# A change to a kernel

A Trainium2 kernel in Tile. Each change is traced through the code before it is run; then its result is given, and at the end why.

## The inputs

From the reference program:

~~~python
D_MODEL = 1024
BATCH = 1
SEQ = 256
DEPTH = 1
N_MIXERS = 4
NORM_EPS = 1e-6
NEG_INF = -1e30
F32 = jnp.float32
MOBA_HEADS = 16
MOBA_HEAD_DIM = D_MODEL // MOBA_HEADS
MOBA_BLOCK = 256
MOBA_TOPK = 3
MOBA_Q_CHUNK = 16
RWKV_HEAD_DIM = 64
RWKV_HEADS = D_MODEL // RWKV_HEAD_DIM
RWKV_DECAY_LORA = 64
RWKV_AAA_LORA = 64
RWKV_GATE_LORA = 160
RWKV_GN_EPS = 64e-5
RWKV_N_MIX = 6
SSD_D_INNER = 2 * D_MODEL
SSD_HEAD_DIM = 64
SSD_HEADS = SSD_D_INNER // SSD_HEAD_DIM
SSD_GROUPS = 4
SSD_STATE = 128
SSD_CONV = 4
SSD_CHUNK = 128
SSD_CONV_DIM = SSD_D_INNER + 2 * SSD_GROUPS * SSD_STATE
SSD_IN_DIM = SSD_D_INNER + SSD_CONV_DIM + SSD_HEADS
SSD_NORM_EPS = 1e-5
CONF_KERNEL = 31
CONF_LN_EPS = 1e-5
D_FF = 2816
FFN_CONV = 3
HEAD_DIM = 64
N_SB_HEADS = 8
N_FOX_HEADS = 8
SB_WIDTH = N_SB_HEADS * HEAD_DIM
FOX_WIDTH = N_FOX_HEADS * HEAD_DIM
MIX_WIDTH = SB_WIDTH + FOX_WIDTH
IN_WIDTH = 3 * SB_WIDTH + 3 * FOX_WIDTH + N_FOX_HEADS
BLOCK_Q = 128
N_MOD = 9
EPS = 1e-6
def setup_inputs(seed=0):
    out = dict(first_inputs(seed))
    for name, value in second_inputs(seed + 1).items():
        if name != "x":
            out[name + "_2"] = value
    return out
def setup_inputs(seed=0):
    import zlib
    import numpy as np
    out = dict(_drawn_inputs(seed))
    spreads = {}
    factors = {'norm_mix': 6.647,
     'norm_ffn': 3.605,
     'ffn_conv_b': 6.878,
     'b_mod_2': 3.667,
     'g_ffn1_2': 6.365,
     'g_mix_2': 4.587,
     'g_q_2': 8.0,
     'g_k_2': 8.0,
     'g_ffn2_2': 7.975}
    for name, (base, spread) in spreads.items():
        noise = np.random.default_rng([zlib.crc32(name.encode()), seed]).standard_normal(out[name].shape)
        drawn = base * np.exp(spread * noise) if base else spread * noise
        out[name] = jnp.asarray(drawn.astype(out[name].dtype))
    for name, factor in factors.items():
        out[name] = (out[name] * factor).astype(out[name].dtype)
    return out
~~~

## The kernel

This version passes the check below.

~~~python
from contextlib import ExitStack
import numpy as np
import concourse.bass as bass
import concourse.tile as tile
from concourse import mybir
from concourse.masks import make_identity
from concourse._compat import with_exitstack
F32 = mybir.dt.float32
F32R = mybir.dt.float32r
AF = mybir.ActivationFunctionType
ALU = mybir.AluOpType
AX = mybir.AxisListType
P = 128
T = 256
D = 1024
KT = D // P
NJ = 2816 // P
NPAIR = 8
PC = 1024
EPS = 1e-6
BIG = float(2.0**100)
def _stream():
    s = []
    for w in ("a", "b"):
        for p in range(NPAIR):
            s += [(w, "q", p), (w, "k", p)]
            if p == 2:
                s += [(w, "v", i) for i in range(4)]
            if p == V1_AFTER[w]:
                s += [(w, "v", i) for i in range(4, 8)]
        s += [(w, "o", p) for p in range(NPAIR)]
        for f in ("0", "1") if w == "a" else ("2",):
            for j in range(NJ):
                s += [(f, "g", j), (f, "u", j)]
                if j >= LAG:
                    s.append((f, "d", j - LAG))
            s += [(f, "d", j) for j in range(NJ - LAG, NJ)]
    return s
LAG = 3
V1_AFTER = {"a": 5, "b": 2}
PIECES = _stream()
NPIECES = len(PIECES)
PER_LOAD = 2
LOAD_AHEAD = 6
SPLIT_AHEAD = 4
SPLIT_DELAY = 100
SB_FOX = [0, 4, 1, 5, 2, 6, 3, 7]
VEC = {}
_off = 0
for _n, _w in (("nm", 8), ("nf", 8), ("nfin", 8), ("g1", 8), ("gm", 8), ("g2", 8), ("bmod", 72),
               ("gq", 4), ("gk", 4), ("cw0", 44), ("cw1", 44), ("cw2", 44), ("cb", 44), ("bf", 1)):
    VEC[_n] = (_off, _w)
    _off += _w
NVEC = _off
@with_exitstack
def block_kernel(ctx: ExitStack, tc: tile.TileContext, xT, vec, crep, wstream, wf, wmod, out):
    nc = tc.nc
    act, dve, pool, pe = nc.scalar, nc.vector, nc.gpsimd, nc.tensor
    const = ctx.enter_context(tc.tile_pool(name="const", bufs=1))
    work = ctx.enter_context(tc.tile_pool(name="work", bufs=2))
    wpool = ctx.enter_context(tc.tile_pool(name="wpool", bufs=3))
    psum = ctx.enter_context(tc.tile_pool(name="psum", bufs=2, space=bass.MemoryType.PSUM))
    uid = [0]
    def nm(s):
        uid[0] += 1
        return f"{s}_{uid[0]}"
    def ctile(shape, name, dt=F32):
        return const.tile(shape, dt, tag=name, name=name)
    def small(tag, shape, bufs=2):
        return work.tile(shape, F32, tag=tag, name=nm(tag), bufs=bufs)
    def dense_bank():
        return psum.tile([P, 512], F32, tag="dense", name=nm("dense"), bufs=2)
    def side_bank():
        return psum.tile([P, 512], F32, tag="side", name=nm("side"), bufs=2)
    def acc_bank(i):
        return psum.tile([P, 512], F32, tag=f"acc{i}", name=nm("acc"), bufs=1)
    def wt(n=512):
        return work.tile([P, 512], F32, tag="w", name=nm("w"), bufs=7)[:, 0:n]
    def pt(n=384):
        return work.tile([P, 384], F32R, tag="pt", name=nm("pt"), bufs=8)[:, 0:n]
    def f32(ap):
        return ap.bitcast(F32)
    def mm(o, lhsT, rhs, start=False, stop=False):
        tc.keep_in_program_order(pe.matmul(o, lhsT, rhs, start=start, stop=stop, skip_group_check=True))
    def mm3(o, sh, sl, mh, ml, start=False, stop=False):
        mm(o, sh, mh, start=start)
        mm(o, sh, ml)
        mm(o, sl, mh, stop=stop)
    def transpose(o, i):
        n = i.shape[0]
        tc.keep_in_program_order(pe.transpose(o, i, ident[0:n, 0:n]))
    side = []
    def later(n, fn):
        side.append([n, fn])
    def step(n):
        for t in side:
            t[0] -= n
        while True:
            due = [t for t in side if t[0] <= 0]
            if not due:
                return
            side.remove(due[0])
            due[0][1]()
    def hurry():
        step(max(1, min(t[0] for t in side)))
    vecs = ctile([P, NVEC], "vecs")
    nc.sync.dma_start(vecs, vec)
    x = ctile([P, KT, T], "x")
    nc.sync.dma_start(x[:, 0:4], xT[:, 0:4])
    def vcol(name, i=0, n=1):
        o = VEC[name][0] + i
        return vecs[:, o : o + n]
    index_of = {pc: i for i, pc in enumerate(PIECES)}
    raw, hi, lo = {}, {}, {}
    state = {"loaded": 0, "split": 0}
    def load_to(i):
        while state["loaded"] <= min(i, NPIECES - 1):
            n = state["loaded"]
            k = min(PER_LOAD, NPIECES - n)
            t = wpool.tile([P, PER_LOAD * PC], F32, tag="w32", name=nm("w32"), bufs=4)
            nc.sync.dma_start(t[:, : k * PC], wstream[:, n * PC : (n + k) * PC])
            for i_ in range(k):
                raw[PIECES[n + i_]] = t[:, i_ * PC : (i_ + 1) * PC]
            state["loaded"] += k
    def split_to(i):
        while state["split"] <= min(i, NPIECES - 1):
            pc = PIECES[state["split"]]
            load_to(state["split"])
            pr = tc.cur_priority
            tc.cur_priority = pr + SPLIT_DELAY
            h = wpool.tile([P, PC], F32R, tag="wh", name=nm("wh"), bufs=6)
            l = wpool.tile([P, PC], F32R, tag="wl", name=nm("wl"), bufs=6)
            act.copy(h, raw[pc])
            dve.tensor_tensor(out=l, in0=raw[pc], in1=f32(h), op=ALU.subtract)
            tc.cur_priority = pr
            hi[pc], lo[pc] = h, l
            state["split"] += 1
    def weights(pc):
        i = index_of[pc]
        load_to(i + LOAD_AHEAD)
        split_to(i + SPLIT_AHEAD)
        return hi[pc], lo[pc]
    load_to(1)
    nc.sync.dma_start(x[:, 4:8], xT[:, 4:8])
    load_to(3)
    wfs = ctile([P, KT, 8], "wfs")
    act.dma_start(wfs, wf)
    def big(tag, dt):
        return const.tile([P, 1536], dt, tag=tag, name=nm(tag), bufs=1)
    vh, vl = [None, None], [None, None]
    def v_alloc():
        for i in range(2):
            for lst, tag in ((vh, "va" if i == 0 else "vb"), (vl, "vc" if i == 0 else "vd")):
                lst[i] = big(tag, F32R).rearrange("p (t a f) -> p t a f", t=2, a=4)
                pool.memset(f32(lst[i][:, :, :, 64:128]), 0.0)
    ident = ctile([P, P], "ident")
    make_identity(nc, ident)
    identr = ctile([P, P], "identr", F32R)
    dve.tensor_copy(identr, ident)
    ones = ctile([P, P], "ones")
    pool.memset(ones, 1.0)
    mhalf = ctile([P, 8], "mhalf")
    pool.memset(mhalf, -0.5)
    cmask = ctile([P, T], "cmask")
    pool.memset(cmask, 0.0)
    pool.affine_select(out=cmask[:, P:T], in_=cmask[:, P:T], compare_op=ALU.is_ge,
                       fill=BIG, base=0, pattern=[[-1, P]], channel_multiplier=1)
    tmp = wt(P)
    pool.memset(tmp, 0.0)
    pool.affine_select(out=tmp, in_=tmp, compare_op=ALU.is_gt,
                       fill=-BIG, base=0, pattern=[[1, P]], channel_multiplier=-1)
    smask = ctile([P, P], "smask", F32R)
    dve.tensor_copy(smask, tmp)
    tmp2 = wt(T)
    pool.memset(tmp2, -1.0)
    pool.affine_select(out=tmp2[:, 0:P], in_=tmp2[:, 0:P], compare_op=ALU.is_ge,
                       fill=0.0, base=0, pattern=[[-1, P]], channel_multiplier=1)
    ntri = ctile([P, T], "ntri", F32R)
    dve.tensor_copy(ntri, tmp2)
    ctri = ctile([P, P], "ctri")
    pool.memset(ctri, 1.0)
    pool.affine_select(out=ctri, in_=ctri, compare_op=ALU.is_ge,
                       fill=0.0, base=0, pattern=[[1, P]], channel_multiplier=-1)
    hsel = ctile([P, 2], "hsel")
    pool.memset(hsel, 1.0)
    pool.affine_select(out=hsel[:, 0:1], in_=hsel[:, 0:1], compare_op=ALU.is_ge,
                       fill=0.0, base=63, pattern=[[0, 1]], channel_multiplier=-1)
    pool.affine_select(out=hsel[:, 1:2], in_=hsel[:, 1:2], compare_op=ALU.is_ge,
                       fill=0.0, base=-64, pattern=[[0, 1]], channel_multiplier=1)
    tmp3 = wt(8)
    pool.memset(tmp3, 0.0)
    for b in (0, -32):
        pool.affine_select(out=tmp3, in_=tmp3, compare_op=ALU.not_equal, fill=1.0, base=b,
                           pattern=[[-1, 8]], channel_multiplier=1)
    fsel = ctile([P, 8], "fsel", F32R)
    dve.tensor_copy(fsel, tmp3)
    ftr = ctile([P, T], "ftr", F32R)
    pool.memset(f32(ftr), 0.0)
    lf40 = ctile([P, 2, 40], "lf40")
    pool.memset(lf40, 0.0)
    gf2 = ctile([P, KT, 2], "gf2")
    pool.memset(gf2[:, :, 0], 1.0)
    pool.tensor_tensor(out=gf2[:, :, 1], in0=vcol("nfin", 0, 8), in1=vcol("nfin", 0, 8), op=ALU.mult)
    hh = ctile([P, KT, T + 2], "hh", F32R)
    hl = ctile([P, KT, T + 2], "hl", F32R)
    osto = ctile([P, 2, NPAIR, T], "osto", F32R)
    modacc = ctile([P, 72], "modacc")
    mod = ctile([P, 72], "mod")
    cst = {}
    mstate = {"loaded": 0, "done": 0}
    def mod_start(limit):
        mstate["limit"] = limit
        cst["c"] = big("vd", F32)[:, 0:D]
        act.dma_start(cst["c"], crep)
        act.activation(cst["c"], cst["c"], AF.Silu)
    def mod_load(to):
        while mstate["loaded"] < min(to, mstate["limit"]):
            i = mstate["loaded"]
            raw[("m", i)] = big(("va", "vb", "vc")[i % 3], F32)[:, 0:D]
            nc.sync.dma_start(raw[("m", i)], wmod[:, i])
            mstate["loaded"] += 1
    def mod_steps(j, j0, j1, total):
        if not j0 <= j <= j1:
            return
        n = j1 - j0 + 1
        for _ in range((j - j0 + 1) * total // n - (j - j0) * total // n):
            i = mstate["done"]
            mod_load(i + 3)
            tc.keep_in_program_order(
                dve.scalar_tensor_tensor(out=raw[("m", i)], in0=raw[("m", i)], scalar=1.0, in1=cst["c"],
                                         op0=ALU.mult, op1=ALU.mult, accum_out=modacc[:, i : i + 1]))
            mstate["done"] += 1
    def mod_vectors(s, gname):
        o = 24 * s
        dve.tensor_tensor(out=mod[:, o : o + 16], in0=modacc[:, o : o + 16],
                          in1=vcol("bmod", o, 16), op=ALU.add)
        a = ctile([P, 8], f"ga{s}")
        dve.scalar_tensor_tensor(out=a, in0=mod[:, o + 8 : o + 16], scalar=1.0, in1=vcol(gname, 0, 8),
                                 op0=ALU.add, op1=ALU.mult)
        return a, mod[:, o : o + 8]
    def mod_gate(s, f):
        o = 24 * s + 16
        dve.tensor_tensor(out=mod[:, o : o + 8], in0=modacc[:, o : o + 8],
                          in1=vcol("bmod", o, 8), op=ALU.add)
        g = ctile([P, 8], f"gate{s}")
        dve.tensor_scalar(g, mod[:, o : o + 8], 1.0, f, op0=ALU.add, op1=ALU.mult)
        return g
    def rstd(s):
        u = small("nu", [P, 2])
        dve.tensor_scalar(u, s, 1.0 / D, EPS, op0=ALU.mult, op1=ALU.add)
        r = small("nr", [P, 2])
        pool.tensor_tensor(out=r, in0=u, in1=mhalf[:, 0:2], op=ALU.pow)
        return r
    def spread_start(rs):
        dg = wt(T).rearrange("p (i q) -> p i q", i=2)
        for i in range(2):
            dve.tensor_scalar(dg[:, i], ones, rs[:, i : i + 1], None, op0=ALU.mult)
        return dg
    def spread_end(dg):
        r = side_bank()
        for i in range(2):
            transpose(r[:, i * P : (i + 1) * P], dg[:, i])
        row = small("row", [P, T])
        act.copy(row, r[:, 0:T])
        return row
    def raw_tile(k, g):
        act.activation(hh[:, k, 0:T], x[:, k], AF.Copy, scale=g[:, k : k + 1])
        dve.scalar_tensor_tensor(out=hl[:, k, 0:T], in0=x[:, k], scalar=g[:, k : k + 1],
                                 in1=f32(hh[:, k, 0:T]), op0=ALU.mult, op1=ALU.subtract)
    def apply_norm(row, g, shift):
        for k in range(KT):
            t = wt(T)
            dve.scalar_tensor_tensor(out=t, in0=x[:, k], scalar=g[:, k : k + 1], in1=row,
                                     op0=ALU.mult, op1=ALU.mult)
            if shift is None:
                act.copy(hh[:, k, 0:T], t)
                dve.tensor_tensor(out=hl[:, k, 0:T], in0=t, in1=f32(hh[:, k, 0:T]), op=ALU.subtract)
            else:
                act.activation(hh[:, k, 0:T], t, AF.Identity, bias=shift[:, k : k + 1])
                dve.scalar_tensor_tensor(out=hl[:, k, 0:T], in0=t, scalar=shift[:, k : k + 1],
                                         in1=f32(hh[:, k, 0:T]), op0=ALU.add, op1=ALU.subtract)
    def begin(g, shift, units, final_g=None):
        n = T if shift is None else T + 2
        if shift is not None:
            for i in range(2):
                act.copy(hh[:, :, T + i], shift)
                dve.tensor_tensor(out=hl[:, :, T + i], in0=shift, in1=f32(hh[:, :, T + i]), op=ALU.subtract)
        sb = side_bank()
        rows_, sq = [], []
        if final_g is None:
            total = wt(T)
            act.activation(total, x[:, 0], AF.Square)
            for k in range(1, KT):
                q = wt(T)
                act.activation(q, x[:, k], AF.Square)
                pool.tensor_tensor(out=total, in0=total, in1=q, op=ALU.add)
        def tiny(k):
            q = wt(T)
            act.activation(q, x[:, k], AF.Square)
            sq.append(q)
        def sums():
            if final_g is None:
                for i in range(2):
                    mm(sb[:, i : i + 1], total[:, i * P : (i + 1) * P], ones[:, 0:1], start=(i == 0), stop=True)
                dg = spread_start(rstd(sb[:, 0:2]))
                later(7, lambda: finish(dg, None))
                return
            s1 = sb[:, 0:4].rearrange("p (i n) -> p i n", i=2)
            r1 = rstd(s1[:, :, 0])
            u2 = small("u2", [P, 2], 1)
            dve.tensor_tensor(out=u2, in0=r1, in1=r1, op=ALU.mult)
            dve.tensor_tensor(out=u2, in0=s1[:, :, 1], in1=u2, op=ALU.mult)
            r2 = rstd(u2)
            r12 = small("r12", [P, 2], 1)
            dve.tensor_tensor(out=r12, in0=r2, in1=r1, op=ALU.mult)
            dg = spread_start(r12)
            later(10, lambda: finish(dg, spread_start(r1)))
        def finish(dg, dg1):
            rows_.append(spread_end(dg))
            if dg1 is not None:
                rows_.append(spread_end(dg1))
        if final_g is None:
            later(18, sums)
        us, banks = [], []
        for i, unit in enumerate(units):
            bs = [acc_bank(2 * i), acc_bank(2 * i + 1)] if i < 2 else [dense_bank(), dense_bank()]
            ws = [weights(pc) for pc in unit]
            for k in range(KT):
                if final_g is not None and i == 0:
                    tiny(k)
                c = slice(k * P, (k + 1) * P)
                for s in range(2):
                    mm3(bs[s][:, 0:n], ws[s][0][:, c], ws[s][1][:, c], hh[:, k, 0:n], hl[:, k, 0:n],
                        start=(k == 0), stop=(k == KT - 1))
                if final_g is not None and i == 0 and k > 0:
                    for kk in (k - 1, k) if k == KT - 1 else (k - 1,):
                        for t in range(2):
                            mm(sb[:, 2 * t : 2 * t + 2], sq[kk][:, t * P : (t + 1) * P], gf2[:, kk],
                               start=(kk == 0 and t == 0), stop=(kk == KT - 1))
                step(2)
            if final_g is not None and i == 0:
                sums()
            banks.append(bs)
        while not rows_:
            hurry()
        apply_norm(rows_[0], g, shift)
        for bs in banks:
            u = wt()
            for s in range(2):
                h = u[:, s * T : (s + 1) * T]
                dve.tensor_tensor(out=h, in0=bs[s][:, 0:T], in1=rows_[0], op=ALU.mult)
                if shift is not None:
                    c = small("wsh", [P, 1])
                    dve.tensor_copy(c, bs[s][:, T : T + 1])
                    act.activation(h, h, AF.Identity, bias=c)
            us.append(u)
        if final_g is not None:
            cst["row"] = rows_[1]
        return us
    def add_to_x(acc, gate, then=None):
        for m in range(KT):
            a = acc[m // 2][:, (m % 2) * T : (m % 2) * T + T]
            if gate is None:
                dve.tensor_tensor(out=x[:, m], in0=a, in1=x[:, m], op=ALU.add)
            else:
                dve.scalar_tensor_tensor(out=x[:, m], in0=a, scalar=gate[:, m : m + 1], in1=x[:, m],
                                         op0=ALU.mult, op1=ALU.add)
            if m % 2:
                then(m - 1)
                then(m)
    def proj_back(acc, pc, ah, al, first, last):
        wh, wl = weights(pc)
        for m in range(KT):
            o = acc[m // 2][:, (m % 2) * T : (m % 2) * T + T]
            c = slice(m * P, (m + 1) * P)
            mm3(o, wh[:, c], wl[:, c], ah, al, start=(first and m % 2 == 0), stop=last)
            step(1)
    def one_tile(b, s, pc):
        wh, wl = weights(pc)
        for k in range(KT):
            c = slice(k * P, (k + 1) * P)
            mm3(b[:, s * T : (s + 1) * T], wh[:, c], wl[:, c], hh[:, k, 0:T], hl[:, k, 0:T],
                start=(k == 0 and s == 0), stop=(k == KT - 1))
            step(1)
    def two_tiles(b, pa, pb):
        one_tile(b, 0, pa)
        one_tile(b, 1, pb)
    def ffn(f, g, shift, per_unit, final_g=None):
        us = begin(g, shift, [((f, "g", j), (f, "u", j)) for j in range(3)], final_g)
        pend = {}
        for j in range(NJ):
            if j < len(us):
                b = us[j]
            else:
                b = dense_bank() if j % 2 else side_bank()
                two_tiles(b, (f, "g", j), (f, "u", j))
            w = wt()
            sg, a = w[:, 0:T], w[:, T : 2 * T]
            ah, al = pt(T), pt(T)
            if f == "0":
                cc = wt().rearrange("p (s t) -> p s t", s=2)
                for s in range(2):
                    act.activation(cc[:, s], b[:, s * T : (s + 1) * T], AF.Identity,
                                   bias=vcol("cb", s * NJ + j), scale=vcol("cw2", s * NJ + j))
                for s in range(2):
                    for tap in (1, 2):
                        dve.scalar_tensor_tensor(
                            out=cc[:, s, tap:], in0=b[:, s * T : (s + 1) * T - tap],
                            scalar=vcol(f"cw{2 - tap}", s * NJ + j), in1=cc[:, s, tap:],
                            op0=ALU.mult, op1=ALU.add)
                act.activation(sg, cc[:, 0], AF.Silu)
                dve.tensor_tensor(out=a, in0=sg, in1=cc[:, 1], op=ALU.mult)
            else:
                act.activation(sg, b[:, 0:T], AF.Silu)
                dve.tensor_tensor(out=a, in0=b[:, T : 2 * T], in1=sg, op=ALU.mult)
            act.copy(ah, a)
            dve.tensor_tensor(out=al, in0=a, in1=f32(ah), op=ALU.subtract)
            per_unit(j)
            pend[j] = (ah, al)
            if j == LAG:
                acc = [acc_bank(i) for i in range(4)]
            if j >= LAG:
                proj_back(acc, (f, "d", j - LAG), *pend.pop(j - LAG), first=(j == LAG), last=False)
        for j in range(NJ - LAG, NJ):
            proj_back(acc, (f, "d", j), *pend.pop(j), first=False, last=(j == NJ - 1))
        return acc
    def v_chunk(w, c):
        bs = [dense_bank(), dense_bank()]
        for i in range(4):
            wh, wl = weights((w, "v", 4 * c + i))
            for t in range(2):
                b = bs[t]
                tk = slice(t * P, (t + 1) * P)
                for k in (2 * i, 2 * i + 1):
                    r = slice((k % 2) * 512, (k % 2) * 512 + 512)
                    mm(b, hh[:, k, tk], wh[:, r], start=(k == 0))
                    mm(b, hh[:, k, tk], wl[:, r])
                    mm(b, hl[:, k, tk], wh[:, r], stop=(k == KT - 1))
                    step(2)
        for t in range(2):
            src = bs[t].rearrange("p (a s f) -> p a s f", a=4, s=2)
            for s in range(2):
                oh = vh[c][:, t, :, s * 128 : s * 128 + 64]
                ol = vl[c][:, t, :, s * 128 : s * 128 + 64]
                act.copy(oh, src[:, :, s])
                dve.tensor_tensor(out=ol, in0=src[:, :, s], in1=f32(oh), op=ALU.subtract)
    def qk_tiles():
        return (work.tile([P, 2, T], F32R, tag="qkh", name=nm("qkh"), bufs=2),
                work.tile([P, 2, T], F32R, tag="qkl", name=nm("qkl"), bufs=2))
    def qk_plain(b, scale, done):
        qh, ql = qk_tiles()
        act.activation(qh[:, 0], b[:, 0:T], AF.Copy, scale=scale)
        act.copy(qh[:, 1], b[:, T : 2 * T])
        dve.scalar_tensor_tensor(out=ql[:, 0], in0=b[:, 0:T], scalar=scale, in1=f32(qh[:, 0]),
                                 op0=ALU.mult, op1=ALU.subtract)
        dve.tensor_tensor(out=ql[:, 1], in0=b[:, T : 2 * T], in1=f32(qh[:, 1]), op=ALU.subtract)
        later(8, lambda: done((qh, ql)))
    def qk_normed(b, fp, gq, gk, done):
        qk = work.tile([P, 512], F32, tag="qk32", name=nm("qk32"), bufs=1)
        sq = work.tile([P, 512], F32, tag="qsq", name=nm("qsq"), bufs=1)
        act.activation(sq, b, AF.Square)
        act.copy(qk, b)
        def sums():
            s = side_bank()
            for c in range(4):
                mm(s[:, 2 * c : 2 * c + 2], sq[:, c * P : (c + 1) * P], hsel, start=(c == 0), stop=True)
            u = small("hu", [P, 8])
            dve.tensor_scalar(u, s[:, 0:8], 1.0 / 64, EPS, op0=ALU.mult, op1=ALU.add)
            r = small("hr", [P, 8])
            pool.tensor_tensor(out=r, in0=u, in1=mhalf, op=ALU.pow)
            re = sq.rearrange("p (c f) -> p c f", c=8)
            dve.tensor_copy(re, r.unsqueeze(2).to_broadcast([P, 8, 64]))
            later(11, lambda: finish(re))
        def finish(re):
            rb = side_bank()
            for c in range(4):
                transpose(rb[:, c * P : (c + 1) * P], re[:, 2 * c : 2 * c + 2].rearrange("p a b -> p (a b)"))
            for i, g in ((0, gq), (1, gk)):
                dve.scalar_tensor_tensor(out=qk[:, i * T : (i + 1) * T], in0=qk[:, i * T : (i + 1) * T],
                                         scalar=g[:, fp : fp + 1], in1=rb[:, i * T : (i + 1) * T],
                                         op0=ALU.mult, op1=ALU.mult)
            qh, ql = qk_tiles()
            qf, lf = (t.rearrange("p a b -> p (a b)") for t in (qh, ql))
            act.copy(qf, qk)
            dve.tensor_tensor(out=lf, in0=qk, in1=f32(qf), op=ALU.subtract)
            later(8, lambda: done((qh, ql)))
        later(6, sums)
    def rows(s):
        return slice(64 * s, 64 * s + 64)
    att = {"n": 0, "late": False}
    def score_bank():
        if att["late"]:
            return dense_bank()
        att["n"] += 1
        return acc_bank(att["n"] % 4)
    def prob_bank():
        if att["late"]:
            return side_bank()
        att["n"] += 1
        return acc_bank(att["n"] % 4)
    def softmax_scores(qk):
        qh, ql = qk
        bs = [score_bank(), score_bank()]
        for t, (o, n) in enumerate(((0, P), (P, T))):
            tk = slice(t * P, (t + 1) * P)
            for i, (sq, sk) in enumerate(((qh, qh), (qh, ql), (ql, qh))):
                for s in range(2):
                    r = rows(s)
                    mm(bs[s][:, o : o + n], sq[r, 0, tk], sk[r, 1, 0:n], start=(t == 0 and i == 0), stop=(i == 2))
        return bs
    def softmax_probs(b, fq=None, fk=None):
        if fk is not None:
            mm(b[:, 0:P], fk, ftr[:, 0:P])
            mm(b[:, P:384], fk, ftr[:, 0:T], stop=True)
        sm = work.tile([P, 384], F32, tag="pr", name=nm("pr"), bufs=4)
        mn = small("mn", [P, 2], 4)
        for t, (o, n) in enumerate(((0, P), (P, T))):
            dve.tensor_tensor_reduce(sm[:, o : o + n], b[:, o : o + n], cmask[:, T - n : T], 1.0, 3.0e38,
                                     ALU.add, ALU.min, mn[:, t : t + 1])
        if fq is not None:
            mz = small("mz", [P, 2], 4)
            pool.tensor_tensor(out=mz, in0=mn, in1=fq, op=ALU.subtract)
            mn = small("mn2", [P, 2], 4)
            pool.tensor_tensor(out=mn, in0=mz, in1=fq, op=ALU.add)
        sums = small("sums", [P, 2], 4)
        for t, (o, n) in enumerate(((0, P), (P, T))):
            act.activation(sm[:, o : o + n], sm[:, o : o + n], AF.Exp, bias=mn[:, t : t + 1], scale=-1.0,
                           accum_out=sums[:, t : t + 1])
        rs = small("rs", [P, 2], 4)
        dve.reciprocal(rs, sums)
        for t, (o, n) in enumerate(((0, P), (P, T))):
            dve.tensor_scalar(sm[:, o : o + n], sm[:, o : o + n], rs[:, t : t + 1], None, op0=ALU.mult)
        return sm
    def split384(src):
        ph, pl = pt(), pt()
        act.copy(ph, src)
        dve.tensor_tensor(out=pl, in0=src, in1=f32(ph), op=ALU.subtract)
        return ph, pl
    def probs_transposed(prs):
        bs = [prob_bank() for _ in prs]
        for b, pr in zip(bs, prs):
            for i in range(3):
                transpose(b[:, i * P : (i + 1) * P], pr[:, i * P : (i + 1) * P])
        return [split384(b[:, 0:384]) for b in bs]
    def stick_scores(qk):
        qh, ql = qk
        bs = [score_bank(), score_bank()]
        for t, (o, n, q0) in enumerate(((0, T, 0), (T, P, P))):
            tk = slice(t * P, (t + 1) * P)
            for i, (sk, sq) in enumerate(((qh, qh), (qh, ql), (ql, qh))):
                for s in range(2):
                    r = rows(s)
                    mm(bs[s][:, o : o + n], sk[r, 1, tk], sq[r, 0, q0:T], start=(t == 0 and i == 0))
        out_ = []
        for b in bs:
            mm(b[:, 0:P], identr, smask)
            mm(b[:, T:384], identr, smask)
        for b in bs:
            az = wt(384)
            act.activation(az, b[:, 0:384], AF.Abs)
            act.activation(az, az, AF.Exp, scale=-1.0)
            act.activation(az, az, AF.Ln, bias=1.0)
            dve.scalar_tensor_tensor(out=az, in0=b[:, 0:384], scalar=0.0, in1=az, op0=ALU.max, op1=ALU.add)
            sh, sl = (work.tile([P, 384], F32R, tag="sp", name=nm("sp"), bufs=4) for _ in range(2))
            act.copy(sh, az)
            dve.tensor_tensor(out=sl, in0=az, in1=f32(sh), op=ALU.subtract)
            out_.append((b, (sh, sl)))
        return out_
    def stick_weights(scs):
        for b, v in scs:
            for u in v:
                mm(b[:, 0:384], ntri[:, 0:P], u)
                mm(b[:, P : 2 * P], ntri[:, P : 2 * P], u[:, T:384], stop=(u is v[1]))
        out_ = []
        for b, _ in scs:
            w = wt(384)
            act.activation(w, b[:, 0:384], AF.Exp)
            out_.append(split384(w))
        return out_
    def attend(pts, pair):
        c, a = pair // 4, pair % 4
        b = side_bank()
        for s, (ph, pl) in enumerate(pts):
            cs = slice(64 * s, 64 * s + 128)
            mm3(b[:, 0:T], vh[c][:, 0, a, cs], vl[c][:, 0, a, cs], ph[:, 0:T], pl[:, 0:T], start=(s == 0))
            mm3(b[:, P:T], vh[c][:, 1, a, cs], vl[c][:, 1, a, cs], ph[:, T:384], pl[:, T:384], stop=(s == 1))
        oh, ol = osto[:, 0, pair], osto[:, 1, pair]
        act.copy(oh, b[:, 0:T])
        dve.tensor_tensor(out=ol, in0=b[:, 0:T], in1=f32(oh), op=ALU.subtract)
    def attention(w, g, shift, order, qk_fn, score_fn, prob_fn, wait, have, extra=None):
        att["late"] = False
        ready, busy, scored, done = {}, [], set(), set()
        have.discard("v0")
        have.discard("v1")
        def launch():
            p = len(scored)
            if busy or p not in ready:
                return
            if not have.issuperset(wait[p][1]) or (p >= 6 and not att["late"]):
                later(2, launch)
                return
            qk = ready.pop(p)
            busy.append(p)
            sc = score_fn(p, qk)
            scored.add(p)
            later(wait[p][0], lambda: middle(p, sc))
        def middle(p, sc):
            pts = prob_fn(p, sc)
            later(wait[p][2], lambda: last(p, pts))
            busy.pop()
            launch()
        def last(p, pts):
            if f"v{order[p] // 4}" not in have:
                later(4, lambda: last(p, pts))
                return
            attend(pts, order[p])
            done.add(p)
        def chain(p, b):
            while p >= 2 and p - 2 not in scored:
                hurry()
            qk_fn(p, b, lambda qk: (ready.update({p: qk}), launch()))
        us = begin(g, shift, [((w, "q", p), (w, "k", p)) for p in range(3)])
        for p in range(2):
            chain(p, us[p])
        v_chunk(w, 0)
        have.add("v0")
        if extra is not None:
            extra()
        for p in range(2, NPAIR):
            if p < len(us):
                b = us[p]
            else:
                b = dense_bank()
                two_tiles(b, (w, "q", p), (w, "k", p))
            chain(p, b)
            if p == V1_AFTER[w]:
                v_chunk(w, 1)
                have.add("v1")
        while 5 not in scored or busy:
            hurry()
        att["late"] = True
        acc = [acc_bank(i) for i in range(4)]
        for o in range(NPAIR):
            while o not in done:
                hurry()
            proj_back(acc, (w, "o", o), osto[:, 0, order[o]], osto[:, 1, order[o]], first=(o == 0), last=(o == 7))
        return acc
    def moba(g):
        return attention(
            "a", g, None, list(range(NPAIR)),
            lambda p, b, done: qk_plain(b, -0.125, done),
            lambda p, qk: [softmax_probs(b) for b in softmax_scores(qk)],
            lambda p, prs: probs_transposed(prs),
            [(15, (), 8)] * NPAIR, set())
    def forget_prefix(fq, ready):
        wfh = work.tile([P, KT, 8], F32R, tag="wfh", name="wfh", bufs=1)
        wfl = work.tile([P, KT, 8], F32R, tag="wfl", name="wfl", bufs=1)
        act.copy(wfh, wfs)
        dve.tensor_tensor(out=wfl, in0=wfs, in1=f32(wfh), op=ALU.subtract)
        b = side_bank()
        for k in range(KT):
            mm3(b[0:8, 0:T], wfh[:, k], wfl[:, k], hh[:, k, 0:T], hl[:, k, 0:T], start=(k == 0), stop=(k == KT - 1))
        y = small("row", [P, T])[0:8]
        e = wt(T)[0:8]
        bf = vcol("bf")[0:8]
        act.activation(e, b[0:8, 0:T], AF.Abs, bias=bf)
        dve.tensor_scalar(y, b[0:8, 0:T], bf, 0.0, op0=ALU.add, op1=ALU.min)
        act.activation(e, e, AF.Exp, scale=-1.0)
        act.activation(e, e, AF.Ln, bias=1.0)
        dve.tensor_tensor(out=y, in0=y, in1=e, op=ALU.subtract)
        def turn():
            t = side_bank()
            for i in range(2):
                transpose(t[:, 8 * i : 8 * i + 8], y[:, i * P : (i + 1) * P])
            for c in (0, 32):
                dve.tensor_copy(lf40[:, :, c : c + 8], t[:, 0:16].rearrange("p (i h) -> p i h", i=2))
            later(4, cumulate)
        def cumulate():
            f = side_bank()
            mm(f[:, 0:8], ctri, lf40[:, 0, 0:8], start=True, stop=True)
            mm(f[:, 8:16], ones, lf40[:, 0, 0:8])
            mm(f[:, 8:16], ctri, lf40[:, 1, 0:8], stop=True)
            dve.tensor_copy(fq.rearrange("p i h -> p (i h)"), f[:, 0:16])
            g = side_bank()
            mm(g[0:40, 0:P], lf40[:, 0], ctri, start=True)
            mm(g[0:40, P:T], lf40[:, 0], ones)
            mm(g[0:40, P:T], lf40[:, 1], ctri, stop=True)
            th = work.tile([40, T], F32R, tag="fth", name="fth", bufs=1)
            act.copy(th, g[0:40, 0:T])
            act.copy(ftr[0:8], g[0:8, 0:T])
            dve.tensor_tensor(out=ftr[32:40], in0=g[32:40, 0:T], in1=f32(th[32:40]), op=ALU.subtract)
            later(5, ready)
        later(12, turn)
    def mixer(g, shift):
        gq = ctile([P, 4], "gqs")
        dve.tensor_scalar(gq, vcol("gq", 0, 4), -0.125, None, op0=ALU.mult)
        gk = vcol("gk", 0, 4)
        fq = small("fq", [P, 2, 8], 1)
        have = set()
        def qk_fn(p, b, done):
            h = SB_FOX[p]
            if h < 4:
                qk_plain(b, 0.125, done)
            else:
                qk_normed(b, h - 4, gq, gk, done)
        def score_fn(p, qk):
            h = SB_FOX[p]
            if h < 4:
                return stick_scores(qk)
            bs = softmax_scores(qk)
            hs = [2 * (h - 4) + s for s in range(2)]
            return [softmax_probs(bs[s], fq[:, :, hs[s]], fsel[:, hs[s] : hs[s] + 1].to_broadcast([P, P]))
                    for s in range(2)]
        def prob_fn(p, sc):
            return stick_weights(sc) if SB_FOX[p] < 4 else probs_transposed(sc)
        wait = [(18, (), 10) if h < 4 else (18, ("f",), 8) for h in SB_FOX]
        return attention("b", g, shift, SB_FOX, qk_fn, score_fn, prob_fn, wait, have,
                         lambda: forget_prefix(fq, lambda: have.add("f")))
    for k in range(KT):
        raw_tile(k, vcol("nm", 0, 8))
    v_alloc()
    acc = moba(vcol("nm", 0, 8))
    add_to_x(acc, None, lambda m: raw_tile(m, vcol("nf", 0, 8)))
    mod_start(64)
    acc = ffn("0", vcol("nf", 0, 8), None, lambda j: mod_steps(j, 2, 18, 16))
    ga, shift = mod_vectors(0, "g1")
    gfg = ctile([P, 8], "gfg")
    dve.tensor_tensor(out=gfg, in0=ga, in1=vcol("nfin", 0, 8), op=ALU.mult)
    add_to_x(acc, None, lambda m: raw_tile(m, gfg))
    def unit_of_ffn1(j):
        mod_steps(j, 3, 21, 48)
        if 4 <= j < 4 + KT:
            dve.scalar_tensor_tensor(out=x[:, j - 4], in0=x[:, j - 4], scalar=vcol("nfin", j - 4), in1=cst["row"],
                                     op0=ALU.mult, op1=ALU.mult)
    acc = ffn("1", gfg, shift, unit_of_ffn1, vcol("nfin", 0, 8))
    gate = mod_gate(0, 0.5)
    ga, shift = mod_vectors(1, "gm")
    add_to_x(acc, gate, lambda m: raw_tile(m, ga))
    v_alloc()
    tc.keep_in_program_order(act.preload_act_table_set("natural_log_exp_and_others"))
    acc = mixer(ga, shift)
    gate = mod_gate(1, 1.0)
    ga2, shift = mod_vectors(2, "g2")
    add_to_x(acc, gate, lambda m: raw_tile(m, ga2))
    mod_start(72)
    acc = ffn("2", ga2, shift, lambda j: mod_steps(j, 3, 18, 8))
    gate = mod_gate(2, 0.5)
    add_to_x(acc, gate, lambda m: nc.sync.dma_start(out[:, m - 1 : m + 1], x[:, m - 1 : m + 1]) if m % 2 else None)
def _feat(v):
    return np.ascontiguousarray(v.reshape(-1, P).T)
def _cols(w, c0):
    return w[:, c0 : c0 + P].reshape(KT, P, P).transpose(1, 0, 2).reshape(P, PC)
def layout(inputs):
    g = {k: np.asarray(v) for k, v in inputs.items()}
    xT = np.ascontiguousarray(g["x"][0].T.reshape(KT, P, T).transpose(1, 0, 2))
    cw = g["ffn_conv_w"][0]
    bf = np.zeros((P, 1), np.float32)
    bf[0:8, 0] = g["b_f_2"][0]
    vec = np.concatenate(
        [_feat(g["norm_mix"][0]), _feat(g["norm_ffn"][0]), _feat(g["norm_final"]), _feat(g["g_ffn1_2"][0]),
         _feat(g["g_mix_2"][0]), _feat(g["g_ffn2_2"][0]), _feat(g["b_mod_2"][0]), _feat(g["g_q_2"][0].reshape(-1)),
         _feat(g["g_k_2"][0].reshape(-1)), _feat(cw[0]), _feat(cw[1]), _feat(cw[2]), _feat(g["ffn_conv_b"][0]), bf],
        axis=1)
    crep = np.ascontiguousarray(np.broadcast_to(g["c_2"][0], (P, D)))
    wqkv, wo = g["moba_w_qkv"][0], g["moba_w_o"][0]
    win, wo2 = g["w_in_2"][0], g["w_o_2"][0]
    up0 = g["ffn_w_up"][0]
    ff = {
        "0": (up0[:, : NJ * P], up0[:, NJ * P :], g["ffn_w_down"][0]),
        "1": (g["w1_gate_2"][0], g["w1_up_2"][0], g["w1_down_2"][0]),
        "2": (g["w2_gate_2"][0], g["w2_up_2"][0], g["w2_down_2"][0]),
    }
    def vpiece(w, c0, i):
        return w[2 * i * P : (2 * i + 2) * P, c0 : c0 + 512].reshape(2, P, 512).transpose(1, 0, 2).reshape(P, PC)
    def piece(pc):
        w, kind, i = pc
        if w == "a":
            if kind == "v":
                return vpiece(wqkv, 2 * D + 512 * (i // 4), i % 4)
            if kind == "o":
                return wo[i * P : (i + 1) * P]
            return _cols(wqkv, (0 if kind == "q" else D) + i * P)
        if w == "b":
            if kind == "v":
                return vpiece(win, 1024 + 1536 * (i // 4), i % 4)
            h = SB_FOX[i]
            if kind == "o":
                return wo2[h * P : (h + 1) * P]
            base = (0 if kind == "q" else 512) + (h * P if h < 4 else 1536 + (h - 4) * P)
            return _cols(win, base)
        gate, up, down = ff[w]
        if kind == "d":
            return down[i * P : (i + 1) * P]
        return _cols(gate if kind == "g" else up, i * P)
    ws = np.empty((P, NPIECES * PC), np.float32)
    for n, pc in enumerate(PIECES):
        ws[:, n * PC : (n + 1) * PC] = piece(pc)
    wf = np.ascontiguousarray(win[:, 3072:3080].reshape(KT, P, 8).transpose(1, 0, 2))
    wmod = np.ascontiguousarray(g["w_mod_2"][0].T.reshape(72, P, D).transpose(1, 0, 2))
    return {"xT": xT, "vec": np.ascontiguousarray(vec), "crep": crep, "wstream": ws, "wf": wf, "wmod": wmod}
def kernel(**inputs):
    import concourse.bacc as _bacc
    import concourse.tile as _tile
    from concourse import mybir as _mybir
    from concourse.bass_utils import run_bass_kernel_spmd as _run
    nc = _bacc.Bacc("TRN2", target_bir_lowering=False, num_devices=1)
    arrays, args = {}, []
    for name, a in layout(inputs).items():
        arrays[f"in_{name}_dram"] = a
        args.append(nc.dram_tensor(f"in_{name}_dram", a.shape, _mybir.dt.from_np(a.dtype), kind="ExternalInput").ap())
    args.append(nc.dram_tensor("out_0_dram", (P, KT, T), _mybir.dt.float32, kind="ExternalOutput").ap())
    with _tile.TileContext(nc) as tc:
        block_kernel(tc, *args)
    r = _run(nc, [arrays], core_ids=[0])
    got = r.results[0]["out_0_dram"]
    return np.ascontiguousarray(got.transpose(2, 1, 0).reshape(1, T, D))
~~~

## The check

Each version is built for the chip and then run in the instruction-level simulator with its race detector on. The run must end, and the outputs must be finite and agree with the reference within bounds. A version can fail by a data race, a semaphore race, a deadlock, NaN or inf, wrong values, a read of memory that it has not written, or a refusal by the build. The simulator fills memory that was never written with NaN and refuses most reads of bytes that still belong to an earlier tile. Tile gives a tile its slot at its first write; tiles of one tag take their slots in the order in which the code first writes them, while other ready work may be reordered; a deadlock over slots is found when the kernel is built.

## Change 1, to the kernel above

~~~diff
--- before.py
+++ after.py
@@ -425,7 +425,7 @@
             proj_back(acc, (f, "d", j), *pend.pop(j), first=False, last=(j == NJ - 1))
         return acc
     def v_chunk(w, c):
-        bs = [dense_bank(), dense_bank()]
+        bs = [side_bank(), side_bank() if c == 0 and w == "a" else dense_bank()]
         for i in range(4):
             wh, wl = weights((w, "v", 4 * c + i))
             for t in range(2):
@@ -439,11 +439,9 @@
                     step(2)
         for t in range(2):
             src = bs[t].rearrange("p (a s f) -> p a s f", a=4, s=2)
-            for s in range(2):
-                oh = vh[c][:, t, :, s * 128 : s * 128 + 64]
-                ol = vl[c][:, t, :, s * 128 : s * 128 + 64]
-                act.copy(oh, src[:, :, s])
-                dve.tensor_tensor(out=ol, in0=src[:, :, s], in1=f32(oh), op=ALU.subtract)
+            oh, ol = (v[c][:, t].rearrange("p a (s f) -> p a s f", s=3)[:, :, 0:3:2] for v in (vh, vl))
+            act.copy(oh, src)
+            dve.tensor_tensor(out=ol, in0=src, in1=f32(oh), op=ALU.subtract)
     def qk_tiles():
         return (work.tile([P, 2, T], F32R, tag="qkh", name=nm("qkh"), bufs=2),
                 work.tile([P, 2, T], F32R, tag="qkl", name=nm("qkl"), bufs=2))
@@ -657,7 +655,7 @@
         wfl = work.tile([P, KT, 8], F32R, tag="wfl", name="wfl", bufs=1)
         act.copy(wfh, wfs)
         dve.tensor_tensor(out=wfl, in0=wfs, in1=f32(wfh), op=ALU.subtract)
-        b = side_bank()
+        b = dense_bank()
         for k in range(KT):
             mm3(b[0:8, 0:T], wfh[:, k], wfl[:, k], hh[:, k, 0:T], hl[:, k, 0:T], start=(k == 0), stop=(k == KT - 1))
         y = small("row", [P, T])[0:8]
~~~

### Trace

1. The hunks in order.
 - `v_chunk` banks: `bs` goes from two `dense` tiles to one `side` tile plus either a second `side` (w "a", c 0) or a `dense` tile.
 - `v_chunk` evacuation: two copies and two subtracts per token tile become one of each, over a strided view of `vh`/`vl`.
 - `forget_prefix`: accumulator `b` moves from `side` to `dense`.
 No pool size or constant changes; both tags keep `bufs=2`.

2. Does w "a", c 0 deadlock, with both `side` slots held across `step(2)`? Each `v_chunk` makes 4·2·2 = 16 calls of `step(2)`, 32 units. Before it, `begin` has used `sb` and one `spread_end` bank; `rstd` and `act.copy(row, ...)` read them, and `while not rows_` ensures both were issued. The pending tasks come from `chain(0)` and `chain(1)`, both `qk_plain`: after 8 units `launch`, with `score_bank`; after 15 `middle`, with `prob_bank`. With `att["late"] = False` both return `acc_bank`. After 8 more, `last` finds "v0" missing and requeues by 4. `attend`, the one user of `side`, is therefore not reached before `have.add("v0")`. The two holds meet no other request.

3. w "b", c 0: one `side` slot is held by bs[0]. The tasks are pair 0 (plain, stick scores in `acc`) and pair 1, head 4, `qk_normed`. Its `sums` takes a side bank at 6 units and `finish` another `rb` 11 units later. Can `rb` be stuck? The Tile allocator gives slots from a free pool, so `s` takes the remaining slot. Its only reader is `dve.tensor_scalar(u, s[:, 0:8], ...)`, which needs no later PE work; then `rb` takes the same slot and the two `scalar_tensor_tensor` lines drain it. `launch` of pair 1 polls for "f", and `last(0)` polls for "v0". No wait points at the end of the chunk.

4. w "b", c 1, after p = 2, is the busiest stretch: `turn` (t), `cumulate` (f, then g) and `attend` of pairs under "v0" all share the one free slot. PE program order has f's three matmuls, then g's. g needs f's slot, released by `dve.tensor_copy(fq..., f[:, 0:16])`, whose inputs precede g. t is released by two copies into `lf40`, g by `th`, `ftr` writes. `attend` is released by its `osto` copies. Each release depends on earlier PE instructions only, so the stretch is serial, not cyclic.

5. w "a", c 1, after p = 5: `attend` of pairs 0 to 3 uses the second side slot; pairs 4 and 5 require "v1" and requeue. Same form as step 4. The bs[1] `dense` tile sits beside p = 5's projection bank, which `qk_plain` reads directly, so two slots suffice.

6. `forget_prefix` in `dense`: b is filled by 24 matmuls with no `step` between, then read by Abs and by `y`. The dense tile of c 0 is drained by its own copies. The next dense request is c 1's bs[1], and two slots exist. The start clears quadrant 0 of the bank; the write covers partitions 0 to 7, and only these are read. The next tile there starts with its own start flag over 128 partitions.

7. The view: `big` has 1536 columns = 2·4·192. `v[c][:, t]` is [128, 4, 192]; s=3 gives 64-wide thirds, and `0:3:2` picks thirds 0 and 2, columns 0–63 and 128–191. The old slices were `s * 128 : s * 128 + 64`, the same columns. `src` is [128, 4, 2, 64], shapes equal, element order a, s, f. The middle third stays the zeros of `v_alloc`.

8. Operand legality: three free dims, output steps 192, 128, 1. The Trainium skill's Vector operand page names three 3-D patterns for tensor-tensor, and its SBUF page keeps partitions apart from the step/count pairs, so three fit. One PSUM input, the other `f32(oh)` in SBUF, a same-size bitcast; the output is SBUF. The copy to `oh` precedes the subtract through Tile's tracking. Starts are 4-byte aligned.

9. Accumulation: `start=(k == 0)` falls on the first matmul of each bank, i = 0, and the two banks are distinct tiles, so no clear reaches the other's sums.

10. Forecast: no fault found. The riskiest access is `cumulate`'s g while `v_chunk("b", 1)` holds a side slot; the `fq` copy of f frees the other. A pass is expected.

Verdict before the run: it passes the check (chance of passing: 87 in 100).

### Result

The version passed the check.

## Why change 1 passed

A near version deadlocked:

~~~text
DeadlockException: Deadlock detected!
Tile vd_1290_8317 (needed by I-8318, InstDMACopy from kernel.py::214) is waiting for a slot of tag 'vd' of pool 'const' (bufs=1); all of that tag's slots are held by vd_968_6543.
Tile vb_1377_8788 (needed by I-8789, InstDMACopy from kernel.py::220) is waiting for a slot of tag 'vb' of pool 'const' (bufs=1); all of that tag's slots are held by vb_967_6541.
Tile vc_1378_8790 (needed by I-8791, InstDMACopy from kernel.py::220) is waiting for a slot of tag 'vc' of pool 'const' (bufs=1); all of that tag's slots are held by vc_966_6539.
[cut]
~~~

From that version to this one:

~~~diff
--- before.py
+++ after.py
@@ -426,5 +426,5 @@
         return acc
     def v_chunk(w, c):
-        bs = [side_bank() if c == 0 else dense_bank(), side_bank()]
+        bs = [side_bank(), side_bank() if c == 0 and w == "a" else dense_bank()]
         for i in range(4):
             wh, wl = weights((w, "v", 4 * c + i))
~~~

It could most easily have broken in `v_chunk("b", 0)`. `chain(1, us[1])` has just queued `sums` of `qk_normed` (`SB_FOX[1]` is 4) with `later(6, sums)`. The chunk advances 16 × 2 = 32 units, so `sums` and, 11 units later, `finish` are issued inside it, and each asks for a `side_bank()`.

The line `bs = [side_bank(), side_bank() if c == 0 and w == "a" else dense_bank()]` leaves one of the two `side` slots free there. `s` is drained by the `tensor_scalar` into `u`, then `rb` by the two multiplies into `qk`. Two `side` tiles are taken only for "a", c 0, where every pair goes through `qk_plain` and its scores use `acc` banks.

The near version took both `side` slots for every c 0. In the mixer, `sums` then waits for a slot whose release needs the chunk's remaining matmuls, while `keep_in_program_order` puts those behind the matmuls of `sums`. The printed part of the message names only later victims: DMAs waiting for `vd`, `vb` and `vc`. Their holders are likely the mixer's V tiles, which are never finished with. The deciding rule comes from the code: two slots per tag and the PE program order.

On a chip. No chip run of this version is shown, and a pass in the simulator leaves that open.

The trace in hindsight. The forecast was right. Step 3 decided it: one `side` slot stays free at "b", c 0, and `s` and `rb` pass through it in turn. Two steps are false in a detail that does not change the verdict. Step 3 lets `last(0)` poll for "v0", but it falls due at 8 + 18 + 10 = 36 units, after the chunk's 32, when "v0" is already there. Step 5 places `attend` of pairs 0 to 3 beside the chunk's `side` tile, but with the waits of 15 and 8 and 16 units per pair all four are issued before the chunk's first matmul; only the requeues of pairs 4 and 5 fall inside it. Recounted: 16 calls and 32 units per chunk, 24 matmuls in `forget_prefix`, 1536 = 2·4·192, columns 0–63 and 128–191. Step 10 ranks `cumulate`'s `g` as the riskiest access; the near version's deadlock points more likely to `sums` in step 3. The pass settles the doubts over `turn` and `cumulate` in step 4, and over the strided view in steps 7 and 8, for this build and simulator. No step rested on left-out lines.

To carry over. When a change makes a long accumulation hold PSUM slots of another tag, list every deferred callback that can fire between its first matmul and its evacuation, for each caller, and check that a slot of that tag stays free for those that request one under program-ordered matmuls.
